# A change to a kernel

A Trainium2 kernel in raw Bass. Each change is traced through the code before it is run; then its result is given, and at the end why.

## The inputs

From the reference program:

~~~python
D_MODEL = 1024
BATCH = 1
SEQ = 2048
DEPTH = 2
DEC_BATCH = 8
DEC_SEQ = 4
PAST_LEN = 16384
PAGE_SIZE = 128
N_EVEN = (DEPTH + 1) // 2
N_ODD = DEPTH // 2
RWKV_HEAD = 64
RWKV_W = D_MODEL // 2
RWKV_HEADS = RWKV_W // RWKV_HEAD
RWKV_W_LORA = 64
RWKV_A_LORA = 64
RWKV_PROJ = 3 * RWKV_W + RWKV_W_LORA + RWKV_A_LORA
RWKV_GN_EPS = 64e-5
GLA_VW = D_MODEL // 2
GLA_KW = GLA_VW // 2
GLA_HEADS = 4
GLA_DK = GLA_KW // GLA_HEADS
GLA_DV = GLA_VW // GLA_HEADS
GLA_LORA = 16
GLA_GATE_NORM = 16.0
GLA_CHUNK = 64
GLA_PROJ = 2 * GLA_KW + GLA_VW + GLA_LORA
EVEN_WIDTH = RWKV_W + GLA_VW
EVEN_PROJ = RWKV_PROJ + GLA_PROJ + EVEN_WIDTH
CONV_C = D_MODEL
CONV_W = 31
ODD_PROJ = 3 * CONV_C
RMS_EPS = 1e-6
LN_EPS = 1e-5
kernel_name = 'hybrid_rwkv7_gla_conformer_conv_step'
_drawn_inputs = setup_inputs
def setup_inputs(seed: int = 0) -> dict:
    key = jax.random.key(seed)
    ks = iter(jax.random.split(key, 40))
    nrm = lambda shape, s: s * jax.random.normal(next(ks), shape, jnp.float32)
    E, O = N_EVEN, N_ODD
    return {
        'x_prompt': nrm((BATCH, SEQ, D_MODEL), 1.0),
        'x_sample': nrm((DEC_BATCH, DEC_SEQ, D_MODEL), 1.0),
        'state_rwkv_shift': nrm((E, DEC_BATCH, RWKV_PROJ), 1.0),
        'state_rwkv': nrm((E, DEC_BATCH, RWKV_HEADS, RWKV_HEAD, RWKV_HEAD), 0.3),
        'state_gla': nrm((E, DEC_BATCH, GLA_HEADS, GLA_DK, GLA_DV), 0.3),
        'cache_conv': nrm((O, DEC_BATCH, CONV_W - 1, CONV_C), 0.5),
        'norm_even': 1.0 + nrm((E, D_MODEL), 0.05),
        'w_in_even': nrm((E, D_MODEL, EVEN_PROJ), D_MODEL ** -0.5),
        'rwkv_mu': jax.random.uniform(next(ks), (E, RWKV_PROJ), jnp.float32),
        'rwkv_w0': nrm((E, RWKV_W), 0.5),
        'rwkv_w_up': nrm((E, RWKV_W_LORA, RWKV_W), RWKV_W_LORA ** -0.5),
        'rwkv_a0': nrm((E, RWKV_W), 0.1),
        'rwkv_a_up': nrm((E, RWKV_A_LORA, RWKV_W), RWKV_A_LORA ** -0.5),
        'rwkv_k_k': 0.85 + nrm((E, RWKV_W), 0.05),
        'rwkv_k_a': 1.0 + nrm((E, RWKV_W), 0.05),
        'rwkv_r_k': nrm((E, RWKV_HEADS, RWKV_HEAD), 0.1),
        'rwkv_ln_w': 1.0 + nrm((E, RWKV_W), 0.05),
        'rwkv_ln_b': nrm((E, RWKV_W), 0.02),
        'gla_g_up': nrm((E, GLA_LORA, GLA_KW), GLA_LORA ** -0.5),
        'gla_g_b': nrm((E, GLA_KW), 0.1),
        'gla_norm': 1.0 + nrm((E, GLA_DV), 0.05),
        'w_out_even': nrm((E, EVEN_WIDTH, D_MODEL), EVEN_WIDTH ** -0.5),
        'norm_odd': 1.0 + nrm((O, D_MODEL), 0.05),
        'w_in_odd': nrm((O, D_MODEL, ODD_PROJ), D_MODEL ** -0.5),
        'b_in_odd': nrm((O, ODD_PROJ), 0.02),
        'conv_w': nrm((O, CONV_W, CONV_C), CONV_W ** -0.5),
        'conv_b': nrm((O, CONV_C), 0.02),
        'conv_ln_w': 1.0 + nrm((O, CONV_C), 0.05),
        'conv_ln_b': nrm((O, CONV_C), 0.02),
        'w_out_odd': nrm((O, CONV_C, D_MODEL), CONV_C ** -0.5),
        'final_norm': 1.0 + nrm((D_MODEL,), 0.05),
    }
def setup_inputs(seed=0):
    import zlib
    import numpy as np
    out = dict(_drawn_inputs(seed))
    spreads = {}
    factors = {'rwkv_k_k': 5.23,
     'rwkv_ln_w': 2.949,
     'rwkv_ln_b': 7.581,
     'gla_norm': 2.932,
     'conv_b': 4.74,
     'conv_ln_w': 3.469,
     'conv_ln_b': 8.0}
    for name, (base, spread) in spreads.items():
        noise = np.random.default_rng([zlib.crc32(name.encode()), seed]).standard_normal(out[name].shape)
        drawn = base * np.exp(spread * noise) if base else spread * noise
        out[name] = __import__('jax').numpy.asarray(drawn.astype(out[name].dtype))
    for name, factor in factors.items():
        out[name] = (out[name] * factor).astype(out[name].dtype)
    return out
~~~

## The kernel

This version passes the check below. Parts that the changes do not touch are left out, as marked.

~~~python
from contextlib import ExitStack
import math
import numpy as np
import concourse.bass as bass
from concourse import mybir
F32 = mybir.dt.float32
ACT = mybir.ActivationFunctionType
ALU = mybir.AluOpType
P = 128
D = 1024
KT = D // P
SEQ = 2048
SB, SL = 8, 4
NS = SB * SL
T = SEQ + NS
BLK = 512
NB = SEQ // BLK
C = 64
NC = BLK // C
RB = 416
NRB = T // RB
# ... lines 22 to 25 left out
CW = 31
HALO = CW - 1
# ... lines 28 to 43 left out
def build(nc, A):
    ctx = ExitStack()
    with ctx:
        def sb(name, *shape):
            return ctx.enter_context(nc.sbuf_tensor(name, list(shape), F32))
# ... lines 49 to 53 left out
        ps = [ctx.enter_context(nc.psum_tensor(f"bank{i}", [P, 512], F32)) for i in range(8)]
        PJ, EB, Q = ps[0:2], ps[2:4], ps[4:8]
# ... lines 56 to 61 left out
        H = hctx.enter_context(nc.sbuf_tensor("H", [P, KT, T], F32))
# ... lines 63 to 65 left out
        ident, ident2, bones, ones = cst("ident"), cst("ident2"), cst("bones"), cst("ones")
        eps = cst("eps")
        s_ssum = sem("square_sums_ready")
        s_proj = sem("projection_ready")
# ... lines 70 to 82 left out
        s_var = sem("variance_ready")
        a_sq = sem("squares_done")
# ... lines 85 to 96 left out
        v_h = sem("normalised_done")
        v_mix = sem("mixed")
        v_cs = sem("log_decay_summed")
        v_cl = sem("key_sums_clamped")
        v_kn = sem("key_normalised")
# ... lines 102 to 113 left out
        v_o = sem("gated")
# ... lines 115 to 124 left out
        p_u = sem("glu_done")
        p_ys = sem("channel_sum_done")
        v_acc = sem("taps_added")
        s_tap = sem("tensor_taps_added")
        a_dg = sem("tap_diagonals_done")
        v_pr = sem("sample_products_done")
# ... lines 131 to 133 left out
        d_x = [sem("x_loaded0"), sem("x_loaded1")]
        d_w = sem("weights_loaded")
        d_p = sem("parameters_loaded")
        d_s = sem("states_loaded")
        d_o = sem("outputs_stored")
        d_o2 = sem("state_stored")
        d_r = sem("residual_loaded")
        d_g = sem("gate_loaded")
        d_sg = [sem("gate_stored0"), sem("gate_stored1")]
        def norm_stage():
            with nc.sbuf_tensor("xin", [P, KT, RB], F32) as xin, \
                    nc.sbuf_tensor("xsq", [P, KT, RB], F32) as xsq, \
                    nc.sbuf_tensor("rst", [P, RB], F32) as rst, \
                    nc.sbuf_tensor("gn", [P, KT], F32) as gn:
# ... lines 148 to 154 left out
                with nc.Fori(0, NRB) as b:
                    with nc.Block() as block:
                        @block.sync
                        def _(sp):
                            sp.dma_start(xin[:], A["xT"][:, :, bass.ds(b * RB, RB)]).then_inc(d_x[0], 16)
                        @block.scalar
                        def _(act):
                            act.wait_ge(d_x[0], 16)
                            nc.scalar.activation(xsq[:], xin[:], ACT.Square).then_inc(a_sq, 1)
                            act.wait_ge(s_ssum, 1)
                            nc.scalar.activation(rst[:], EB[0][:, 0:RB], ACT.Ln, scale=1.0 / D,
                                                 bias=eps[:, E_RMS:E_RMS + 1]).then_inc(a_ln, 1)
                            act.wait_ge(a_ln, 1)
# ... lines 168 to 181 stand in the diff
                                    H[:, k, bass.ds(b * RB, RB)], xin[:, k, :], gn[:, k:k + 1],
                                    rst[:], ALU.mult, ALU.mult)
                    rounds_end()
        def project(bank, w, t, cols, n, m=P):
            for k in range(KT):
# ... lines 187 to 192 stand in the diff
            with c1:
                def sb(name, *shape):
                    return c1.enter_context(nc.sbuf_tensor(name, list(shape), F32))
                W = sb("W", P, 4, D)
                LT = sb("LT", P, T)
                par = sb("rpar", P, 10)
                omm = sb("romm", P, 4)
                LU = sb("LU", P, P)
                raw = [sb(f"raw{i}", P, 1 + BLK) for i in range(3)]
                raws = [sb(f"raws{i}", P, SB, SL + 1) for i in range(3)]
# ... lines 203 to 217 left out
                r, k, v = sb("r", P, BLK), sb("k", P, BLK), sb("v", P, BLK)
                t0, t1, t2 = sb("t0", P, BLK), sb("t1", P, BLK), sb("t2", P, BLK)
                sg, aa, cs = sb("sg", P, BLK), sb("aa", P, BLK), sb("cs", P, BLK)
                eb, enb, ebm = sb("eb", P, BLK), sb("enb", P, BLK), sb("ebm", P, BLK)
                kkn, kp = sb("kkn", P, BLK), sb("kp", P, BLK)
                bv = [sb(f"bv{i}", P, BLK) for i in range(3)]
                gs = [sb(f"gs{i}", P, BLK) for i in range(3)]
                ebC = [sb(f"ebC{i}", P, SB) for i in range(2)]
                ysb = [sb(f"ysb{i}", P, BLK) for i in range(2)]
                yc, rs = sb("yc", P, BLK), sb("rs", P, BLK)
                with nc.Block() as block:
# ... lines 229 to 232 left out
                    tmp = [t2, sg]
                    @block.sync
                    def _(sp):
                        sp.dma_start(W[:, 0, :], A["w_even"][0]).then_inc(d_w, 16)
                        sp.dma_start(muL, A["mu_lora"]).then_inc(d_p, 16)
                        sp.dma_start(stg, A["shift_in"][12]).then_inc(d_p, 16)
                        sp.wait_ge(p_sh, 2)
                        sp.dma_start(A["shift_out"][12], shl).then_inc(d_o, 16)
                        sp.wait_ge(d_o, 16)
                    @block.gpsimd
                    def _(pool):
                        for z in [*ZR[2:], BKs, VSs, VS, S, BK]:
                            nc.gpsimd.memset(z[:], 0.0)
                        pool.wait_ge(d_p, 32)
                        nc.gpsimd.tensor_copy(rawL[:, :, 0:1].squeeze(2), stg).then_inc(p_set, 1)
                        pool.wait_ge(a_ev, NB + 1)
                        nc.gpsimd.tensor_copy(shl[:, 0:1], LR[:, SEQ - 1:SEQ]).then_inc(p_sh, 1)
                        pool.wait_ge(d_p, 32)
                        nc.gpsimd.tensor_copy(shl[:, 1:1 + SB], rawL[:, :, SL:SL + 1].squeeze(2)).then_inc(p_sh, 1)
                    @block.tensor
                    def _(pe):
                        pe.wait_ge(d_w, 16)
                        for b, (c0, n) in enumerate(COLS):
                            if b >= 2:
                                pe.wait_ge(a_ev, b - 1)
                            project(PJ[b % 2], W, 0, c0, n).then_inc(s_proj, 1)
                    @block.scalar
                    def _(act):
                        for b, (c0, n) in enumerate(COLS):
                            act.wait_ge(s_proj, b + 1)
                            if b < NB:
                                out, src = LR[:, c0:c0 + n], PJ[b % 2][:, 0:n]
                            else:
                                act.wait_ge(d_p, 32)
# ... lines 267 to 326 left out
        def rwkv_step(u, step, W, LT, par, omm, LU, raw, raws, shr, shi, ZRb, BKb, VSb, M, BT, UV, XX, T1, WV, W0, S,
# ... lines 328 to 336 left out
            if e is not None:
                c0, n = COLS[e]
# ... lines 339 to 824 left out
        def gla_stage():
            c1 = ExitStack()
            with c1:
                def sb(name, *shape):
                    return c1.enter_context(nc.sbuf_tensor(name, list(shape), F32))
                B = {
# ... lines 831 to 843 left out
                W, GD = B["W"], B["GD"]
# ... lines 845 to 871 left out
        def gla_step(u, step, B):
            W, GD, par, GL, Sh, Sg, AT, KT_, VT, VM = (B[x] for x in ("W", "GD", "par", "GL", "Sh", "Sg", "AT", "KT", "VT", "VM"))
            q, k, x, la, cs, eb, enb, o, sq, rs = (B[y] for y in ("q", "k", "x", "la", "cs", "eb", "enb", "o", "sq", "rs"))
# ... lines 875 to 878 left out
            if e is not None:
                c0, n = COLS[e]
# ... lines 881 to 893 left out
            with nc.Block() as block:
# ... lines 895 to 991 left out
                def _(act):
# ... lines 993 to 1024 left out
                    if c is not None:
                        for h in range(2):
                            act.wait_ge(s_Y, h + 1)
                            if g is not None:
                                act.wait_ge(v_o, 2 * h + 1)
                            nc.scalar.activation(o[h][:, 0:cn], (Q[3], Q[0])[h][:, 0:cn], ACT.Copy).then_inc(a_y, 1)
                    if e is not None:
                        for h in range(2):
                            evacuate(4 + h, gse[h][:, 0:n], ACT.Silu)
                @block.vector
                def _(dve):
                    if e is not None:
                        dve.wait_ge(s_lora, 1)
                        if step == 0:
                            dve.wait_ge(d_p, 32)
                        nc.vector.tensor_scalar(x[:, 0:n], EB[0][:, 0:n], par[:, G_GB:G_GB + 1], None, ALU.add).then_inc(v_g, 1)
# ... lines 1041 to 1048 left out
                    if e is not None:
# ... lines 1050 to 1053 left out
                        nc.vector.tensor_tensor_scan(cs[:, 0:n], rm, x[:, 0:n], 0.0, ALU.mult, ALU.add).then_inc(v_cs, 1)
                    if c is not None and not sample_c:
# ... lines 1056 to 1061 left out
                        for j in range(NC):
                            dve.wait_ge(v_S, 1 + 2 * j)
                            nc.vector.tensor_tensor(Sh[:, j + 1, :], Q[1 + j % 2][:, (j // 2) * P:(j // 2 + 1) * P], Sh[:, j, :],
                                                    ALU.add).then_inc(v_S, 1)
                            dve.wait_ge(v_S, 2 + 2 * j)
                            nc.vector.tensor_scalar(Sh[:, j + 1, :], Sh[:, j + 1, :], ec[:, j:j + 1], None, ALU.mult).then_inc(v_S, 1)
                    if sample_c:
# ... lines 1069 to 1075 left out
                        for i in range(2):
                            nc.vector.tensor_tensor(Sg[:, 4 * i:4 * i + 4, :], Q[1 + i].rearrange("p (s v) -> p s v", v=P),
                                                    Sg[:, 4 * i:4 * i + 4, :], ALU.add).then_inc(v_x1, 1)
# ... lines 1079 to 1081 left out
                    if g is not None:
                        for h in range(2):
                            dve.wait_ge(a_rs, h + 1)
                            nc.vector.tensor_tensor(rs[h][:, 0:m], o[h][:, 0:m], rs[h][:, 0:m], ALU.mult).then_inc(v_o, 1)
                            dve.wait_ge(v_o, 2 * h + 1)
                            nc.vector.scalar_tensor_tensor(rs[h][:, 0:m], rs[h][:, 0:m], par[:, G_NORM:G_NORM + 1],
                                                           B["gs"][g % 3][h][:, 0:m], ALU.mult, ALU.mult).then_inc(v_o, 1)
# ... lines 1089 to 1091 left out
                        nc.vector.tensor_tensor(QGe[:, 0:n], q[:, 0:n], eb[:, 0:n], ALU.mult).then_inc(v_zr, 1)
                        nc.vector.tensor_tensor(KGe[:, 0:n], k[:, 0:n], enb[:, 0:n], ALU.mult).then_inc(v_zr, 1)
                @block.gpsimd
                def _(pool):
                    if e is not None:
                        pool.wait_ge(a_exp, 1)
                        last = eb[:, 0:n].rearrange("p (s j) -> p s j", j=SL if sample_e else C)[:, :, -1:].squeeze(2)
                        nc.gpsimd.tensor_copy(B["ebC"][e % 2][:, :], last).then_inc(p_e, 1)
# ... lines 1100 to 1113 stand in the diff
                        load_o(sp, 0)
                        sp.dma_start(WO[:], A["w_out_even"]).then_inc(d_w, 16)
                        sp.dma_start(gno[:], A["norm_odd"]).then_inc(d_p, 16)
                        for s_, v_ in ((d_x[0], 16), (d_x[1], 16), (d_w, 16), (d_p, 16)):
                            sp.wait_ge(s_, v_)
                rounds_end()
                for step in range(NRB + 1):
                    e = step if step < NRB else None
                    g = step - 1 if step else None
# ... lines 1123 to 1164 stand in the diff
                                act.wait_ge(a_ln, 1)
                                nc.scalar.activation(rs2[:], rs2[:], ACT.Exp, scale=-0.5).then_inc(a_rs, 1)
                        @block.vector
# ... lines 1168 to 1184 stand in the diff
                    rounds_end()
        LAST_PE_TAPS = 13
        def conv_stage():
            c1 = ExitStack()
            with c1:
                def sb(name, *shape):
                    return c1.enter_context(nc.sbuf_tensor(name, list(shape), F32))
                B = {
                    "W": [sb(f"oW{i}", P, 3, D) for i in range(2)], "par": [sb(f"opar{i}", P, 4) for i in range(2)],
# ... lines 1194 to 1201 stand in the diff
                    one = (lambda a: a[t:t + 1]) if static else (lambda a: a[bass.ds(t, 1)])
                    sp.dma_start(B["W"][i][:], one(A["w_odd"]).rearrange("c j p n -> p (c j) n")).then_inc(d_w, 16)
                    sp.dma_start(B["par"][i][:], one(A["odd_par"]).rearrange("c p n -> p (c n)")).then_inc(d_p, 16)
                    sp.dma_start(B["cw"][i][:], one(A["conv_w"]).rearrange("c p n -> p (c n)")).then_inc(d_p, 16)
                with nc.Block() as block:
                    @block.sync
                    def _(sp):
                        load(sp, 0, 0, True)
                        sp.wait_ge(d_w, 16)
                        sp.wait_ge(d_p, 32)
                    @block.gpsimd
                    def _(pool):
                        nc.gpsimd.memset(ysum[:], 0.0)
                        for i in range(2):
                            nc.gpsimd.memset(B["U"][i][:, 0:HALO], 0.0)
# ... lines 1217 to 1221 left out
                    conv_step(B, j * 2 + 3, j * 2 + 2, j * 2 + 1, 1, False)
                conv_step(B, None, CT - 1, CT - 2, 0, True)
                conv_step(B, None, None, CT - 1, 1, True)
        def conv_step(B, e, c, g, i, static):
            W, par, U, Us = B["W"][i], B["par"][i], B["U"][i], B["Us"][i]
            U2, Us2, cw2, par2 = B["U"][1 - i], B["Us"][1 - i], B["cw"][1 - i], B["par"][1 - i]
            acc, accg, sg, va, gt, dg, pr = B["acc"][1 - i], B["acc"][i], B["sg"], B["va"], B["gt"], B["dg"], B["pr"]
# ... lines 1229 to 1236 stand in the diff
                @block.sync
                def _(sp):
                    if e is not None:
                        sp.dma_start(Us[:, :, 0:HALO], one(A["conv_in"], e).rearrange("c p s j -> p (c s) j")).then_inc(d_s, 16)
                    if g is not None:
                        sp.dma_start(one(A["Y"], g).rearrange("c p n -> p (c n)"), accg[:]).then_inc(d_o2, 16)
                    if e is not None and not last_e:
                        sp.dma_start(B["W"][1 - i][:], one(A["w_odd"], e + 1).rearrange("c j p n -> p (c j) n")).then_inc(d_w, 16)
                        if c is not None:
                            sp.wait_ge(v_acc, nv)
                            sp.wait_ge(v_smp, 1)
                        sp.dma_start(B["par"][1 - i][:], one(A["odd_par"], e + 1).rearrange("c p n -> p (c n)")).then_inc(d_p, 16)
                        sp.dma_start(B["cw"][1 - i][:], one(A["conv_w"], e + 1).rearrange("c p n -> p (c n)")).then_inc(d_p, 16)
                        sp.wait_ge(d_w, 16)
                        sp.wait_ge(d_p, 32)
# ... lines 1252 to 1277 stand in the diff
                        for d in range(npe):
# ... lines 1279 to 1285 stand in the diff
                            if b >= 2:
                                if t < 2:
                                    act.wait_ge(p_u, b - 1)
                                else:
                                    act.wait_ge(d_sg[b % 2], 16 * (b // 2))
                            nc.scalar.activation(dst[b % 2][:, 0:n], RING[x % NR][:, 0:n], func, bias=par[:, t:t + 1]).then_inc(a_ev, 1)
                        act.wait_ge(a_ev, 3 * b + 3)
# ... lines 1293 to 1311 stand in the diff
                def _(dve):
                    if c is None:
                        return
                    for j in range(SL):
                        nc.vector.tensor_tensor(pr[:, :, j * SB:(j + 1) * SB], Us2[:, :, j:j + CW].rearrange("p s d -> p d s"),
                                                cw2[:, :].unsqueeze(2).to_broadcast([P, CW, SB]), ALU.mult).then_inc(v_pr, 1)
                    dve.wait_ge(v_pr, SL)
                    nc.vector.tensor_reduce(accs.rearrange("p (s j) -> p j s", j=SL),
                                            pr[:, :, :].rearrange("p d (j s) -> p j s d", s=SB), mybir.AxisListType.X,
                                            ALU.add).then_inc(v_pr, 1)
                    dve.wait_ge(v_pr, SL + 1)
                    nc.vector.tensor_scalar(accs, accs, par2[:, O_CB:O_CB + 1], None, ALU.add).then_inc(v_smp, 1)
                    for d in range(npe, CW):
                        out, src, w = acc[:, 0:SEQ], U2[:, d:d + SEQ], cw2[:, d:d + 1]
                        if d == npe:
                            nc.vector.tensor_scalar(out, src, w, par2[:, O_CB:O_CB + 1], ALU.mult, ALU.add).then_inc(v_acc, 1)
                        else:
                            dve.wait_ge(v_acc, d - npe)
                            nc.vector.scalar_tensor_tensor(out, src, w, out, ALU.mult, ALU.add).then_inc(v_acc, 1)
                    dve.wait_ge(v_acc, nv)
                    for b in range(NB if npe else 0):
                        dve.wait_ge(s_tap, b + 1)
                        out = acc[:, b * BLK:(b + 1) * BLK]
                        nc.vector.tensor_tensor(out, out, Q[b][:, :], ALU.add).then_inc(v_sum, 1)
            rounds_end()
        def final_stage():
            c1 = ExitStack()
            with c1:
# ... lines 1340 to 1409 stand in the diff
                                act.wait_ge(a_ln, 1)
                                nc.scalar.activation(rsf[:], rsf[:], ACT.Exp, scale=-0.5).then_inc(a_rs, 1)
# ... lines 1412 to 1418 stand in the diff
                                act.wait_ge(a_ln, n0 + 1)
# ... lines 1420 to 1462 stand in the diff
        gla_stage()
        even_out_stage()
        conv_stage()
        hctx.close()
        final_stage()
def constants():
    K = np.zeros((P, NCONST), np.float32)
# ... lines 1470 to 1473 left out
    live = (s < NS) & (t < NS) & (s // SL == t // SL)
# ... lines 1475 to 1483 left out
    put("ones", 1.0)
    put("reset", (np.arange(BLK) % C != 0)[None, :])
    put("resets", (np.arange(NS) % SL != 0)[None, :])
    put("seq", (s < NS) & (s // SL == np.arange(SB)[None, :]))
    put("maskG", (r // C == c // C) & (r <= c))
    put("maskGs", (r < NS) & (c < NS) & (r // SL == c // SL) & (r <= c))
# ... lines 1490 to 1493 left out
def kernel(**inputs):
# ... lines 1495 to 1499 left out
    def col(x):
        return x.reshape(-1, P).T
    def pad_row(x):
        return np.concatenate([x, np.zeros_like(x[:1])], 0)
    x = np.concatenate([I["x_prompt"].reshape(SEQ, D), I["x_sample"].reshape(NS, D)], 0)
# ... lines 1505 to 1521 left out
    w_odd = np.stack([np.stack([tiles(wo[:, j * D + c * P:j * D + (c + 1) * P]) for j in range(3)]) for c in range(CT)])
    b3 = I["b_in_odd"][0].reshape(3, CT, P)
    arrays = {
        "const": constants(),
        "xT": x.T.reshape(KT, P, T).transpose(1, 0, 2),
# ... lines 1527 to 1531 left out
        "shift_in": np.stack([shift[:, a:a + P].T for a in order]),
# ... lines 1533 to 1544 left out
        "w_out_odd": tiles(I["w_out_odd"][0]),
# ... lines 1546 to 1554 left out
    A = {}
    for name, a in arrays.items():
        arrays[name] = a = np.ascontiguousarray(a)
        A[name] = nc.dram_tensor("in_" + name, a.shape, F32, kind="ExternalInput").ap()
    for name, shape in outs.items():
        A[name] = nc.dram_tensor("out_" + name, shape, F32, kind="ExternalOutput").ap()
    for name, shape in scratch.items():
        A[name] = nc.dram_tensor("tmp_" + name, shape, F32, kind="Internal").ap()
# ... lines 1563 to 1577 left out
~~~

## The check

Each version is built for the chip and then run in the instruction-level simulator with its race detector on. The run must end, and the outputs must be finite and agree with the reference within bounds. A version can fail by a data race, a semaphore race, a deadlock, NaN or inf, wrong values, a read of memory that it has not written, or a refusal by the build. The simulator fills memory that was never written with NaN and refuses most reads of bytes that still belong to an earlier tile.

## Change 1, to the kernel above

~~~diff
--- before.py
+++ after.py
@@ -168,14 +168,12 @@
                             nc.scalar.activation(rst[:], rst[:], ACT.Exp, scale=-0.5).then_inc(a_rs, 1)
                         @block.tensor
                         def _(pe):
-                            pe.wait_ge(a_sq, 1)
-                            for k in range(KT):
-                                mm = nc.tensor.matmul(EB[0][:, 0:RB], ones, xsq[:, k, :],
-                                                      start=(k == 0), stop=(k == KT - 1))
-                            mm.then_inc(s_ssum, 1)
+                            pe.wait_ge(v_cl, 1)
+                            nc.tensor.matmul(EB[0][:, 0:RB], ones, xsq[:, 0, :], start=True, stop=True).then_inc(s_ssum, 1)
                         @block.vector
                         def _(dve):
                             dve.wait_ge(d_x[0], 16)
+                            sum_tiles(dve, xsq, 1, v_pr, v_cl)
                             dve.wait_ge(a_rs, 1)
                             for k in range(KT):
                                 nc.vector.scalar_tensor_tensor(
@@ -187,6 +185,16 @@
                 mm = nc.tensor.matmul(bank[0:m, 0:n], w[:, t, k * P:k * P + m], H[:, k, cols:cols + n],
                                       start=(k == 0), stop=(k == KT - 1))
             return mm
+        def sum_tiles(dve, x, squares, halved, done, before=0):
+            dve.wait_ge(a_sq, squares)
+            w = KT // 2
+            while w > 1:
+                nc.vector.tensor_tensor(x[:, 0:w, :], x[:, 0:w, :], x[:, w:2 * w, :], ALU.add).then_inc(halved, 1)
+                before += 1
+                dve.wait_ge(halved, before)
+                w //= 2
+            nc.vector.tensor_tensor(x[:, 0, :], x[:, 0, :], x[:, 1, :], ALU.add).then_inc(done, 1)
+            return before
         COLS = [(b * BLK, BLK) for b in range(NB)] + [(SEQ, NS)]
         def rwkv_stage():
             c1 = ExitStack()
@@ -1100,14 +1108,17 @@
             rounds_end()
         BANKS = [*Q, *PJ]
         def even_out_stage():
-            with nc.sbuf_tensor("WO", [P, KT, D], F32) as WO, nc.sbuf_tensor("ob0", [P, KT, RB], F32) as ob0, \
-                    nc.sbuf_tensor("ob1", [P, KT, RB], F32) as ob1, nc.sbuf_tensor("xr0", [P, KT, RB], F32) as xr0, \
-                    nc.sbuf_tensor("xr1", [P, KT, RB], F32) as xr1, nc.sbuf_tensor("gno", [P, KT], F32) as gno, \
-                    nc.sbuf_tensor("rs2", [P, RB], F32) as rs2:
-                ob, xr = (ob0, ob1), (xr0, xr1)
+            c1 = ExitStack()
+            with c1:
+                def sb(name, *shape):
+                    return c1.enter_context(nc.sbuf_tensor(name, list(shape), F32))
+                WO = sb("WO", P, KT, D)
+                ob = [sb(f"ob{i}", P, KT, RB) for i in range(3)]
+                xr = [sb(f"xr{i}", P, KT, RB) for i in range(3)]
+                gno, rs2 = sb("gno", P, KT), sb("rs2", P, RB)
                 def load_o(sp, b):
-                    sp.dma_start(ob[b % 2][:], A["O"][:, :, b * RB:(b + 1) * RB].rearrange("k p n -> p k n")).then_inc(d_x[0], 16)
-                    sp.dma_start(xr[b % 2][:], A["xT"][:, :, b * RB:(b + 1) * RB]).then_inc(d_x[1], 16)
+                    sp.dma_start(ob[b % 3][:], A["O"][:, :, b * RB:(b + 1) * RB].rearrange("k p n -> p k n")).then_inc(d_x[0], 16)
+                    sp.dma_start(xr[b % 3][:], A["xT"][:, :, b * RB:(b + 1) * RB]).then_inc(d_x[1], 16)
                 with nc.Block() as block:
                     @block.sync
                     def _(sp):
@@ -1123,42 +1134,35 @@
                     with nc.Block() as block:
                         @block.sync
                         def _(sp):
+                            if step + 1 < NRB:
+                                load_o(sp, step + 1)
                             if g is not None:
-                                sp.dma_start(A["X2"][:, :, g * RB:(g + 1) * RB], xr[g % 2][:]).then_inc(d_o, 16)
+                                sp.dma_start(A["X2"][:, :, g * RB:(g + 1) * RB], xr[g % 3][:]).then_inc(d_o, 16)
                             if step + 1 < NRB:
-                                b = step + 1
-                                if g is not None:
-                                    sp.wait_ge(d_o, 16)
-                                    sp.wait_ge(s_ssum, 1)
-                                    sp.wait_ge(v_h, 1)
-                                load_o(sp, b)
                                 sp.wait_ge(d_x[0], 16)
                                 sp.wait_ge(d_x[1], 16)
                             if g is not None:
                                 sp.wait_ge(d_o, 16)
+                        def total(pe):
+                            pe.wait_ge(v_cl, 1)
+                            nc.tensor.matmul(EB[0][:, 0:RB], ones, ob[g % 3][:, 0, :], start=True, stop=True).then_inc(s_ssum, 1)
                         @block.tensor
                         def _(pe):
-                            if e is not None:
-                                for t in range(KT):
-                                    if t >= len(BANKS):
-                                        pe.wait_ge(v_mix, t - len(BANKS) + 1)
-                                    for k in range(KT):
-                                        mm = nc.tensor.matmul(BANKS[t % len(BANKS)][:, 0:RB], WO[:, k, t * P:(t + 1) * P],
-                                                              ob[e % 2][:, k, :], start=(k == 0), stop=(k == KT - 1))
-                                    mm.then_inc(s_proj, 1)
-                                    if t == 1 and g is not None:
-                                        sums(pe)
-                            elif g is not None:
-                                sums(pe)
-                        def sums(pe):
-                            pe.wait_ge(a_sq, 1)
-                            for k in range(KT):
-                                mm = nc.tensor.matmul(EB[0][:, 0:RB], ones, ob[g % 2][:, k, :], start=(k == 0), stop=(k == KT - 1))
-                            mm.then_inc(s_ssum, 1)
+                            for t in range(KT if e is not None else 0):
+                                if t >= len(BANKS):
+                                    pe.wait_ge(v_mix, t - len(BANKS) + 1)
+                                for k in range(KT):
+                                    mm = nc.tensor.matmul(BANKS[t % len(BANKS)][:, 0:RB], WO[:, k, t * P:(t + 1) * P],
+                                                          ob[e % 3][:, k, :], start=(k == 0), stop=(k == KT - 1))
+                                mm.then_inc(s_proj, 1)
+                                if t == 1 and g is not None:
+                                    total(pe)
+                            if e is None:
+                                total(pe)
                         @block.scalar
                         def _(act):
                             if g is not None:
-                                nc.scalar.activation(ob[g % 2][:], xr[g % 2][:], ACT.Square).then_inc(a_sq, 1)
+                                nc.scalar.activation(ob[g % 3][:], xr[g % 3][:], ACT.Square).then_inc(a_sq, 1)
                                 act.wait_ge(s_ssum, 1)
                                 nc.scalar.activation(rs2[:], EB[0][:, 0:RB], ACT.Ln, scale=1.0 / D,
                                                      bias=eps[:, E_RMS:E_RMS + 1]).then_inc(a_ln, 1)
@@ -1168,17 +1172,18 @@
                         def _(dve):
                             def add(t):
                                 dve.wait_ge(s_proj, t + 1)
-                                nc.vector.tensor_tensor(xr[e % 2][:, t, :], BANKS[t % len(BANKS)][:, 0:RB], xr[e % 2][:, t, :],
+                                nc.vector.tensor_tensor(xr[e % 3][:, t, :], BANKS[t % len(BANKS)][:, 0:RB], xr[e % 3][:, t, :],
                                                         ALU.add).then_inc(v_mix, 1)
+                            if g is not None:
+                                sum_tiles(dve, ob[g % 3], 1, v_pr, v_cl)
                             if e is not None:
                                 for t in range(2):
                                     add(t)
                             if g is not None:
                                 dve.wait_ge(a_rs, 1)
                                 for k in range(KT):
-                                    ins = nc.vector.scalar_tensor_tensor(H[:, k, g * RB:(g + 1) * RB], xr[g % 2][:, k, :], gno[:, k:k + 1],
-                                                                         rs2[:], ALU.mult, ALU.mult)
-                                ins.then_inc(v_h, 1)
+                                    nc.vector.scalar_tensor_tensor(H[:, k, g * RB:(g + 1) * RB], xr[g % 3][:, k, :], gno[:, k:k + 1],
+                                                                   rs2[:], ALU.mult, ALU.mult)
                             if e is not None:
                                 for t in range(2, KT):
                                     add(t)
@@ -1194,8 +1199,8 @@
                     "cw": [sb(f"cw{i}", P, CW) for i in range(2)],
                     "U": [sb(f"U{i}", P, HALO + SEQ) for i in range(2)],
                     "Us": [sb(f"Us{i}", P, SB, HALO + SL) for i in range(2)],
-                    "acc": [sb(f"acc{i}", P, T) for i in range(2)], "sg": [sb(f"osg{i}", P, BLK) for i in range(2)],
-                    "va": [sb(f"ova{i}", P, BLK) for i in range(2)], "gt": [sb(f"ogt{i}", P, BLK) for i in range(2)],
+                    "acc": [sb(f"acc{i}", P, T) for i in range(2)], "sg": [sb(f"osg{i}", P, RB) for i in range(2)],
+                    "va": [sb(f"ova{i}", P, RB) for i in range(2)], "gt": [sb(f"ogt{i}", P, RB) for i in range(2)],
                     "dg": sb("dg", P, LAST_PE_TAPS, P), "pr": sb("prs", P, CW, NS),
                 }
                 def load(sp, t, i, static):
@@ -1229,8 +1234,10 @@
             one = (lambda a, t: a[t:t + 1]) if static else (lambda a, t: a[bass.ds(t, 1)])
             accs = acc[:, SEQ:T]
             RING = [*PJ, *EB]
+            BLOCKS = [(b * RB, RB) for b in range(NRB)]
+            TAIL = SEQ - (NRB - 1) * RB
             NR = len(RING)
-            npe = 0 if e is not None else LAST_PE_TAPS
+            npe = LAST_PE_TAPS if e is None and c is not None else 0
             nv = CW - npe
             last_e = e is not None and static and e == CT - 1
             with nc.Block() as block:
@@ -1252,26 +1259,26 @@
                     if g is not None:
                         sp.wait_ge(d_o2, 16)
                     if e is not None:
-                        sp.wait_ge(p_u, NB + 1)
+                        sp.wait_ge(p_u, NRB + 1)
                         sp.dma_start(one(A["conv_p_out"], e).rearrange("c p n -> p (c n)"), U[:, SEQ:SEQ + HALO]).then_inc(d_x[0], 16)
                         sp.dma_start(one(A["conv_s_out"], e).rearrange("c p s j -> p (c s) j"), Us[:, :, SL:SL + HALO]).then_inc(d_x[0], 16)
                         sp.wait_ge(d_x[0], 32)
                 @block.tensor
                 def _(pe):
-                    for b, (c0, n) in enumerate(COLS):
+                    for b, (c0, n) in enumerate(BLOCKS):
                         if e is not None:
                             for t in range(3):
                                 x = 3 * b + t
                                 if x >= NR:
                                     pe.wait_ge(a_ev, x - NR + 1)
                                 project(RING[x % NR], W, t, c0, n).then_inc(s_proj, 1)
-                        if npe and c is not None and b < NB:
-                            if b == 0:
-                                pe.wait_ge(a_dg, npe)
-                            for d in range(npe):
-                                mm = nc.tensor.matmul(Q[b][:, :], dg[:, d, :], U2[:, d + c0:d + c0 + BLK],
-                                                      start=(d == 0), stop=(d == npe - 1))
-                            mm.then_inc(s_tap, 1)
+                    for b in range(NB if npe else 0):
+                        if b == 0:
+                            pe.wait_ge(a_dg, npe)
+                        for d in range(npe):
+                            mm = nc.tensor.matmul(Q[b][:, :], dg[:, d, :], U2[:, d + b * BLK:d + (b + 1) * BLK],
+                                                  start=(d == 0), stop=(d == npe - 1))
+                        mm.then_inc(s_tap, 1)
                 @block.scalar
                 def _(act):
                     if c is not None:
@@ -1279,7 +1286,7 @@
                             nc.scalar.activation(dg[:, d, :], ident, ACT.Copy, scale=cw2[:, d:d + 1]).then_inc(a_dg, 1)
                     if e is None:
                         return
-                    for b, (c0, n) in enumerate(COLS):
+                    for b, (c0, n) in enumerate(BLOCKS):
                         for t, (dst, func) in enumerate(((va, ACT.Identity), (sg, ACT.Sigmoid), (gt, ACT.Silu))):
                             x = 3 * b + t
                             act.wait_ge(s_proj, x + 1)
@@ -1293,19 +1300,18 @@
                         act.dma_start(one(A["SG"], e)[:, :, c0:c0 + n].rearrange("c p n -> p (c n)"),
                                       gt[b % 2][:, 0:n]).then_inc(d_sg[b % 2], 16)
                     for i_ in range(2):
-                        act.wait_ge(d_sg[i_], 16 * len(range(i_, NB + 1, 2)))
+                        act.wait_ge(d_sg[i_], 16 * len(range(i_, NRB, 2)))
                 @block.gpsimd
                 def _(pool):
                     if e is not None:
-                        for b, (c0, n) in enumerate(COLS):
+                        for b, (c0, n) in enumerate(BLOCKS):
                             pool.wait_ge(a_ev, 3 * b + 2)
-                            if b < NB:
-                                nc.gpsimd.tensor_tensor(U[:, HALO + c0:HALO + c0 + n], va[b % 2][:, 0:n], sg[b % 2][:, 0:n],
-                                                        ALU.mult).then_inc(p_u, 1)
-                            else:
-                                pool.wait_ge(d_s, 16)
-                                nc.gpsimd.tensor_tensor(Us[:, :, HALO:HALO + SL], va[b % 2][:, 0:n].rearrange("p (s j) -> p s j", j=SL),
-                                                        sg[b % 2][:, 0:n].rearrange("p (s j) -> p s j", j=SL), ALU.mult).then_inc(p_u, 1)
+                            m = n if b < NRB - 1 else TAIL
+                            nc.gpsimd.tensor_tensor(U[:, HALO + c0:HALO + c0 + m], va[b % 2][:, 0:m], sg[b % 2][:, 0:m],
+                                                    ALU.mult).then_inc(p_u, 1)
+                        pool.wait_ge(d_s, 16)
+                        nc.gpsimd.tensor_tensor(Us[:, :, HALO:HALO + SL], va[b % 2][:, m:n].rearrange("p (s j) -> p s j", j=SL),
+                                                sg[b % 2][:, m:n].rearrange("p (s j) -> p s j", j=SL), ALU.mult).then_inc(p_u, 1)
                     if g is not None:
                         nc.gpsimd.tensor_tensor(ysum[:], ysum[:], accg[:], ALU.add).then_inc(p_ys, 1)
                 @block.vector
@@ -1340,70 +1346,80 @@
                 def sb(name, *shape):
                     return c1.enter_context(nc.sbuf_tensor(name, list(shape), F32))
                 WO = sb("WO2", P, KT, D)
-                yb = [sb(f"yb{i}", P, KT, RB) for i in range(2)]
-                sgb = sb("sgb", P, KT, RB)
+                yb = [sb(f"yb{i}", P, KT, RB) for i in range(3)]
+                sgb = [sb(f"sgb{i}", P, KT, RB) for i in range(2)]
                 sq = sb("fsq", P, KT, RB)
-                xr = [sb(f"fx{i}", P, KT, RB) for i in range(3)]
+                xr = [sb(f"fx{i}", P, KT, RB) for i in range(4)]
                 rsl, rsf = sb("rsl", P, RB), sb("rsf", P, RB)
                 lw, lb, fn = sb("lw", P, KT), sb("lb", P, KT), sb("fn", P, KT)
                 def rows(a, b):
                     return a[:, :, b * RB:(b + 1) * RB]
+                def load_y(sp, b):
+                    sp.dma_start(yb[b % 3][:], A["Y"][:, :, b * RB:(b + 1) * RB].rearrange("k p n -> p k n")).then_inc(d_x[0], 16)
+                    sp.dma_start(sgb[b % 2][:], A["SG"][:, :, b * RB:(b + 1) * RB].rearrange("k p n -> p k n")).then_inc(d_g, 16)
                 with nc.Block() as block:
                     @block.sync
                     def _(sp):
-                        sp.dma_start(WO[:], A["w_out_odd"]).then_inc(d_w, 16)
+                        load_y(sp, 0)
                         for dst, name in ((lw, "ln_w"), (lb, "ln_b"), (fn, "final_norm")):
                             sp.dma_start(dst[:], A[name]).then_inc(d_p, 16)
-                        sp.wait_ge(d_w, 16)
-                        sp.wait_ge(d_p, 48)
+                        for s_, v_ in ((d_x[0], 16), (d_g, 16), (d_p, 48)):
+                            sp.wait_ge(s_, v_)
                 rounds_end()
-                for step in range(NRB + 2):
+                for step in range(NRB + 3):
                     a = step if step < NRB else None
                     e = step - 1 if 1 <= step <= NRB else None
-                    g = step - 2 if step >= 2 else None
+                    g = step - 2 if 2 <= step <= NRB + 1 else None
+                    out = step - 3 if step >= 3 else None
                     with nc.Block() as block:
                         @block.sync
                         def _(sp):
+                            if step == 0:
+                                sp.dma_start(WO[:], A["w_out_odd"]).then_inc(d_w, 16)
                             if a is not None:
-                                sp.dma_start(yb[a % 2][:], A["Y"][:, :, a * RB:(a + 1) * RB].rearrange("k p n -> p k n")).then_inc(d_x[0], 16)
-                                sp.dma_start(sgb[:], A["SG"][:, :, a * RB:(a + 1) * RB].rearrange("k p n -> p k n")).then_inc(d_g, 16)
-                                sp.dma_start(xr[a % 3][:], rows(A["X2"], a)).then_inc(d_r, 16)
-                            if g is not None:
-                                sp.wait_ge(v_o, KT)
-                                sp.dma_start(rows(A["yT"], g), xr[g % 3][:]).then_inc(d_o, 16)
-                                sp.wait_ge(d_o, 16)
+                                sp.dma_start(xr[a % 4][:], rows(A["X2"], a)).then_inc(d_r, 16)
+                            if step + 1 < NRB:
+                                load_y(sp, step + 1)
+                            if out is not None:
+                                sp.dma_start(rows(A["yT"], out), xr[out % 4][:]).then_inc(d_o, 16)
                             if a is not None:
                                 sp.wait_ge(d_r, 16)
+                            if step + 1 < NRB:
+                                sp.wait_ge(d_x[0], 16)
+                                sp.wait_ge(d_g, 16)
+                            if out is not None:
+                                sp.wait_ge(d_o, 16)
+                            if step == 0:
+                                sp.wait_ge(d_w, 16)
+                        def final_total(pe):
+                            pe.wait_ge(v_cl, 1)
+                            nc.tensor.matmul(BANKS[5][:, 0:RB], ones, sq[:, 0, :], start=True, stop=True).then_inc(s_ssum, 1)
+                        def centred_total(pe):
+                            pe.wait_ge(v_cl, 1 + (g is not None))
+                            nc.tensor.matmul(EB[1][:, 0:RB], ones, sq[:, 0, :], start=True, stop=True).then_inc(s_var, 1)
                         @block.tensor
                         def _(pe):
                             if a is not None:
                                 nc.tensor.matmul(EB[0][:, 0:RB], ones, ysum[:, a * RB:(a + 1) * RB], start=True, stop=True).then_inc(s_mean, 1)
-                            if e is not None:
-                                for t in range(KT):
-                                    if t >= 5:
-                                        pe.wait_ge(v_mix, t - 4)
-                                    for k in range(KT):
-                                        mm = nc.tensor.matmul(BANKS[t % 5][:, 0:RB], WO[:, k, t * P:(t + 1) * P], yb[e % 2][:, k, :],
-                                                              start=(k == 0), stop=(k == KT - 1))
-                                    mm.then_inc(s_proj, 1)
-                                    if t == 2 and g is not None:
-                                        final_sums(pe)
-                            elif g is not None:
-                                final_sums(pe)
-                            if a is not None:
-                                pe.wait_ge(a_sq, 1 + (g is not None))
+                            for t in range(KT if e is not None else 0):
+                                if t >= 5:
+                                    pe.wait_ge(v_mix, t - 4)
                                 for k in range(KT):
-                                    mm = nc.tensor.matmul(EB[1][:, 0:RB], ones, sq[:, k, :], start=(k == 0), stop=(k == KT - 1))
-                                mm.then_inc(s_var, 1)
-                        def final_sums(pe):
-                            pe.wait_ge(a_sq, 1)
-                            for k in range(KT):
-                                mm = nc.tensor.matmul(BANKS[5][:, 0:RB], ones, sq[:, k, :], start=(k == 0), stop=(k == KT - 1))
-                            mm.then_inc(s_ssum, 1)
+                                    mm = nc.tensor.matmul(BANKS[t % 5][:, 0:RB], WO[:, k, t * P:(t + 1) * P], yb[e % 3][:, k, :],
+                                                          start=(k == 0), stop=(k == KT - 1))
+                                mm.then_inc(s_proj, 1)
+                                if t == 1 and g is not None:
+                                    final_total(pe)
+                                if t == 3 and a is not None:
+                                    centred_total(pe)
+                            if e is None and g is not None:
+                                final_total(pe)
+                            if e is None and a is not None:
+                                centred_total(pe)
                         @block.scalar
                         def _(act):
                             if g is not None:
-                                nc.scalar.activation(sq[:], xr[g % 3][:], ACT.Square).then_inc(a_sq, 1)
+                                nc.scalar.activation(sq[:], xr[g % 4][:], ACT.Square).then_inc(a_sq, 1)
                                 act.wait_ge(s_ssum, 1)
                                 nc.scalar.activation(rsf[:], BANKS[5][:, 0:RB], ACT.Ln, scale=1.0 / D,
                                                      bias=eps[:, E_RMS:E_RMS + 1]).then_inc(a_ln, 1)
@@ -1412,7 +1428,7 @@
                             if a is not None:
                                 n0 = 1 if g is not None else 0
                                 act.wait_ge(v_yc, KT)
-                                nc.scalar.activation(sq[:], yb[a % 2][:], ACT.Square).then_inc(a_sq, 1)
+                                nc.scalar.activation(sq[:], yb[a % 3][:], ACT.Square).then_inc(a_sq, 1)
                                 act.wait_ge(s_var, 1)
                                 nc.scalar.activation(rsl[:], EB[1][:, 0:RB], ACT.Ln, scale=1.0 / D,
                                                      bias=eps[:, E_LN:E_LN + 1]).then_inc(a_ln, 1)
@@ -1420,43 +1436,50 @@
                                 nc.scalar.activation(rsl[:], rsl[:], ACT.Exp, scale=-0.5).then_inc(a_rs, 1)
                                 for k in range(KT):
                                     act.wait_ge(v_kn, k + 1)
-                                    nc.scalar.activation(yb[a % 2][:, k, :], yb[a % 2][:, k, :], ACT.Silu, scale=lw[:, k:k + 1],
+                                    nc.scalar.activation(yb[a % 3][:, k, :], yb[a % 3][:, k, :], ACT.Silu, scale=lw[:, k:k + 1],
                                                          bias=lb[:, k:k + 1]).then_inc(a_gl, 1)
                         @block.gpsimd
                         def _(pool):
                             if a is not None:
-                                pool.wait_ge(d_g, 16)
                                 for k in range(KT):
                                     pool.wait_ge(a_gl, k + 1)
-                                    nc.gpsimd.tensor_tensor(yb[a % 2][:, k, :], yb[a % 2][:, k, :], sgb[:, k, :], ALU.mult).then_inc(p_u, 1)
+                                    nc.gpsimd.tensor_tensor(yb[a % 3][:, k, :], yb[a % 3][:, k, :], sgb[a % 2][:, k, :],
+                                                            ALU.mult).then_inc(p_u, 1)
                         @block.vector
                         def _(dve):
                             n0 = 1 if g is not None else 0
                             if a is not None:
-                                dve.wait_ge(d_x[0], 16)
                                 dve.wait_ge(s_mean, 1)
                                 for k in range(KT):
-                                    nc.vector.scalar_tensor_tensor(yb[a % 2][:, k, :], EB[0][:, 0:RB], -1.0 / D, yb[a % 2][:, k, :],
+                                    nc.vector.scalar_tensor_tensor(yb[a % 3][:, k, :], EB[0][:, 0:RB], -1.0 / D, yb[a % 3][:, k, :],
                                                                    ALU.mult, ALU.add).then_inc(v_yc, 1)
                             def add(t):
                                 dve.wait_ge(s_proj, t + 1)
-                                nc.vector.tensor_tensor(xr[e % 3][:, t, :], BANKS[t % 5][:, 0:RB], xr[e % 3][:, t, :],
+                                nc.vector.tensor_tensor(xr[e % 4][:, t, :], BANKS[t % 5][:, 0:RB], xr[e % 4][:, t, :],
                                                         ALU.add).then_inc(v_mix, 1)
+                            steps = 0
+                            if g is not None:
+                                steps = sum_tiles(dve, sq, 1, v_pr, v_cl)
                             if e is not None:
-                                for t in range(4):
+                                for t in range(2):
                                     add(t)
                             if g is not None:
                                 dve.wait_ge(a_rs, 1)
                                 for k in range(KT):
-                                    nc.vector.scalar_tensor_tensor(xr[g % 3][:, k, :], xr[g % 3][:, k, :], fn[:, k:k + 1], rsf[:],
+                                    nc.vector.scalar_tensor_tensor(xr[g % 4][:, k, :], xr[g % 4][:, k, :], fn[:, k:k + 1], rsf[:],
                                                                    ALU.mult, ALU.mult).then_inc(v_o, 1)
+                            if a is not None:
+                                sum_tiles(dve, sq, n0 + 1, v_pr, v_cl, steps)
                             if e is not None:
-                                for t in range(4, KT):
+                                for t in range(2, 4):
                                     add(t)
                             if a is not None:
                                 dve.wait_ge(a_rs, n0 + 1)
                                 for k in range(KT):
-                                    nc.vector.tensor_tensor(yb[a % 2][:, k, :], yb[a % 2][:, k, :], rsl[:], ALU.mult).then_inc(v_kn, 1)
+                                    nc.vector.tensor_tensor(yb[a % 3][:, k, :], yb[a % 3][:, k, :], rsl[:], ALU.mult).then_inc(v_kn, 1)
+                            if e is not None:
+                                for t in range(4, KT):
+                                    add(t)
                     rounds_end()
         norm_stage()
         rwkv_stage()
~~~

### Trace

1. Hunks in order.
   - `norm_stage`: the ones-matmul shrinks from eight tiles to one. The vector engine pre-adds `xsq` through `sum_tiles` (`v_pr`, `v_cl`).
   - New helper `sum_tiles`.
   - `even_out_stage`: `ob` and `xr` go from two slots to three, the loads move first, `v_h` goes, and `total` replaces `sums`.
   - `conv_stage`: `sg`, `va`, `gt` shrink to RB columns.
   - `conv_step`: `BLOCKS`, `TAIL`, new `npe`, wait counts on `p_u` and `d_sg`, taps in their own loop, and a split gpsimd product.
   - `final_stage`: `yb` 3, `sgb` 2, `xr` 4 slots, eight steps, `load_y`, `final_total`, `centred_total`, and a new vector order.

2. `sum_tiles` with KT=8. w=4: tiles 0-3 += 4-7, `halved` to before+1, waited. w=2: tiles 0-1 += 2-3, before+2, waited. At w=1 the loop ends and tile 0 += tile 1 increments `done`. All eight squares are counted once. Each in-place operand overlaps its output exactly, and the Trainium skill's Vector page says `tensor_tensor` has no 2-port mode, so no half-ahead write occurs. That page also says that the DRAIN does not make a same-engine read-after-write safe; here `dve.wait_ge(halved, before)` is the wait that orders each level after the one before.

3. Norm round. Scalar squares `xsq` (`a_sq` 1), vector sums (`v_cl` 1), tensor reads `xsq[:, 0, :]` (`s_ssum` 1), scalar forms `rst` (`a_rs`), vector scales. The removed tensor wait on `a_sq` is covered through `v_cl`. No cycle. Is `v_cl` cleared between trips of the Fori? The body of `rounds_end` is left out. `v_pr` is already used with fixed thresholds in the repeated conv steps, and `v_cl` is made by the same `sem` call. The helper is defined before `norm_stage()` is called.

4. Even-out slots. Step s loads (s+1)%3, projects s%3, and finishes (s-1)%3.
   - s=0: load 1, project 0.
   - s=2: load 0, project 2, finish 1. Slot 0 was finished and stored in step 1, where `sp.wait_ge(d_o, 16)` stands before the round's end.
   - s=4: no load, project 1, finish 0.
   - s=5: finish 1 only.
   
   The early load therefore needs none of the removed waits on `s_ssum`, `v_h` and `d_o`. The store to X2 and the Square both only read `xr[g % 3]`, and the residual adds to it ended a round earlier. `v_h` loses its last waiter there together with its increment.

5. Could the even-out step deadlock? Tensor issues t=0, 1, then waits `v_cl` 1. Vector runs the sum before any `add`, needing only `a_sq` 1 from scalar's first operation. Vector then adds 0 and 1 and waits `a_rs`, which needs `total`, already reachable. t=6 waits `v_mix` 1 and t=7 waits 2, both given by the first two adds. Banks: six in BANKS, with EB[0] apart. At step 5 `if e is None: total(pe)` has g=4; at step 0 neither branch calls it.

6. Even-out space in bytes: H 66560, WO 32768, six 13312 tiles 79872, `gno` and `rs2` 1696, total 180896. `ysum` at T columns would be 8320 more, giving 189216. The constants' width is left out; the printed masks suggest several KiB. About 23 KiB remains below about 208 KiB, so the margin is not a close one.

7. Conv blocks: five of 416 ending at 2080; TAIL = 2048-1664 = 384. The last block writes U columns up to HALO+2047, then the sample product takes columns 384:416, 32 = 8*4, matching `Us[:, :, HALO:HALO+SL]`. `p_u` reaches 5+1=6, and sync waits NRB+1=6. The cache store reads U from 2048 to 2077, all written by the last prompt product.

8. Slot reuse in conv: at b=4 scalar waits `p_u` 3, so block 2's product is done before `va[0]` changes. `gt[0]` waits `d_sg[0]` 32, the stores of blocks 0 and 2, one in flight at a time on that semaphore. Final waits are 48 for even blocks and 32 for odd. The second gpsimd read of slot 0 follows the last block, and no later block overwrites it. Its `a_ev` wait at 14 already covers both operands, and `d_s` 16 is kept.

9. Taps. `npe` is 13 only when e is None and c is a channel, the case where taps were issued before. The tensor reads reach column 12+2048=2060, within 2078. Vector takes taps 13 to 30, nv=18, then adds Q[b] after `s_tap` b+1. With c None every consumer is skipped (`if c is None: return`).

10. Final slots. Step s: `yb` loads (s+1)%3, centres s%3, projects (s-1)%3. `sgb` loads (s+1)%2 while gpsimd reads s%2. `xr` loads s%4, adds (s-1)%4, scales (s-2)%4, stores (s-3)%4. At s=3 these are 3,2,1,0, all distinct. Slot 0 reloads at step 4 after step 3 waited `d_o`. The gpsimd wait on `d_g` was dropped, but that data landed in the previous round through `sp.wait_ge(d_g, 16)`, or in the opening block for step 0. WO is waited in step 0 and first read in step 1. Step 7 only stores out=4.

11. Does the single `sq` collide between its two uses? The first square gives `a_sq` 1. Vector reaches `v_pr` 2 and `v_cl` 1; tensor reads tile 0 and gives `s_ssum`. Scalar squares `yb` into `sq` only after waiting `s_ssum`, so the earlier read and all the sums are finished. The second call starts at before=2, waits `a_sq` 2 and `v_pr` 3, 4, and gives `v_cl` 2, which `centred_total` awaits. At steps 0 and 1, g is None: thresholds are 1 and steps starts at 0.

12. Final progress at s=3. Tensor: mean, t=0,1, `final_total`, t=2,3, `centred_total`, t=4, then t=5,6,7 on `v_mix` 1,2,3. Vector: centre, sum g, add 0,1, scale g, sum a, add 2,3, normalise, add 4-7. `centred_total` needs vector's second sum, which needs s_proj 2 and `a_rs` 1, both earlier. `a_rs` 2 needs `s_var`, which stands before any `v_mix` wait. Bank 2 is rewritten by t=7 after add(2). EB[0], EB[1] and BANKS[5] are outside the five output banks. At s=5 a is None and only `final_total` runs; at s=6 it runs from the e-None branch.

13. Final space: WO 32768, ten tiles 133120, small ones under 4 KiB, with H released; below the earlier sum.

14. Weighing: no fault was followed to a failure. The riskiest new access is the in-place tree on the shared `sq`. It is closed by `act.wait_ge(s_ssum, 1)` before the second Square and by the carried count `steps`. Remaining doubt lies in the left-out body of `rounds_end` and in tensor names. The forecast is a pass.

Verdict before the run: it passes the check (chance of passing: 92 in 100).

### Result

The version passed the check.

## Why change 1 passed

A near version deadlocked:

~~~text
DeadlockException: Deadlock detected!
simulate(): machine quiescent with 40 timeline(s) still parked — deadlock:
  The program has branches, so an instruction said to be still to come may never run.
  Core 0: PE is stuck at I-7860 (Matmult, kernel.py:1279): tap_diagonals_done (Sem161) is 0 and must
~~~

From that version to this one:

~~~diff
--- before.py
+++ after.py
@@ -1238,5 +1238,5 @@
             TAIL = SEQ - (NRB - 1) * RB
             NR = len(RING)
-            npe = 0 if e is not None else LAST_PE_TAPS
+            npe = LAST_PE_TAPS if e is None and c is not None else 0
             nv = CW - npe
             last_e = e is not None and static and e == CT - 1
~~~

The easiest place to break is the last conv call, `conv_step(B, None, None, CT - 1, 1, True)`, where both `e` and `c` are None. The change moves the tap matmuls out of the old guard `if npe and c is not None and b < NB` into `for b in range(NB if npe else 0)`, so `npe` alone now decides whether they issue.

This version's `npe = LAST_PE_TAPS if e is None and c is not None else 0` gives 0 in that call, so TensorE issues no tap and does not wait. In the call before it, with `c` equal to `CT - 1`, `npe` is 13, and the scalar block, under `if c is not None:`, makes the diagonals that `pe.wait_ge(a_dg, npe)` needs.

The near version kept `npe = 0 if e is not None else LAST_PE_TAPS`, which is 13 in the final call. TensorE then waits for `a_dg`, while ScalarE skips its increments because `c` is None. The message fits: PE is stuck at I-7860 with `tap_diagonals_done (Sem161) is 0`. It names no step, but the differing line changes `npe` only where `e` and `c` are both None, so the wait stands in the last call. The deciding rule comes from the code: a wait needs its increments to be issued whenever the wait itself is issued.

On a chip. No chip run of this version is shown, and a pass in the simulator leaves that open.

The trace in hindsight. The forecast was right. Step 9 decided it: `npe` is 13 only where `e` is None and `c` is a channel, exactly when the taps were issued before. It did not spell out that the tensor block had lost its own `c` guard. Step 14 ranks the shared `sq` as the riskiest access; step 11 closes it by `act.wait_ge(s_ssum, 1)` and the carried count, and step 12 finds no cycle in the waits. Step 3 rested on the left-out body of `rounds_end`, and step 6 on an unprinted width of the constants. The pass settles both doubts for the simulator: the reuse of `v_cl` and `v_pr` across rounds holds, and the buffers fit.

To carry over. When a guarded block is moved into a loop of its own and part of the guard is folded into a count, evaluate that count in every call, including the final drain call where all the producers of its semaphore are skipped.
